# A change to a kernel

A Trainium2 kernel in raw Bass. Each change is traced through the code before it is run; then its result is given, and at the end why.

## The inputs

From the reference program:

~~~python
D_MODEL = 1024
BATCH = 1
SEQ = 512
DEPTH = 2
DEC_BATCH = 1
DEC_SEQ = 32
PAST_LEN = 256
CHUNK = 64
NORM_EPS = 1e-6
A_HEADS = 4
A_DK = 128
A_DV = 128
A_W = A_HEADS * A_DV
A_COLS = 4 * A_W + 2 * A_HEADS
FORGET_BIAS_LO = 3.0
FORGET_BIAS_HI = 6.0
B_HEADS = 8
B_KV = 2
B_GROUP = B_HEADS // B_KV
B_HD = 64
B_W = B_HEADS * B_HD
B_COLS = B_W + 2 * B_KV * B_HD
WINDOW = 128
WIN_CHUNKS = WINDOW // CHUNK
NUM_BUCKETS = 32
REL_MAX_DIST = 256
C_HEADS = 8
C_HD = 64
C_W = C_HEADS * C_HD
C_DECAY_LORA = 64
C_AAA_LORA = 64
C_GATE_LORA = 128
C_COLS = 3 * C_W + C_DECAY_LORA + C_AAA_LORA + C_GATE_LORA
GN_EPS = 64e-5
N_BRANCH = 3
IN_COLS = A_COLS + B_COLS + C_COLS + N_BRANCH * D_MODEL
D_FF = -(-8 * D_MODEL // (3 * 256)) * 256
kernel_name = 'hybrid_streaming_encoder_step'
~~~

The reference program's inputs, by name, type and shape:

~~~text
x_prompt: float32 [1, 512, 1024]
x_sample: float32 [1, 32, 1024]
cache_swa_k: float32 [2, 1, 128, 2, 64]
cache_swa_v: float32 [2, 1, 128, 2, 64]
state_mlstm_c: float32 [2, 1, 4, 128, 128]
state_mlstm_n: float32 [2, 1, 4, 128]
state_mlstm_m: float32 [2, 1, 4]
state_rwkv_s: float32 [2, 1, 8, 64, 64]
state_rwkv_shift: float32 [2, 1, 1, 1792]
w_in: float32 [2, 1024, 7688]
norm_mix_pre: float32 [2, 1024]
norm_mix_post: float32 [2, 1024]
norm_ffn_pre: float32 [2, 1024]
norm_ffn_post: float32 [2, 1024]
a_gate_bias: float32 [2, 8]
a_norm: float32 [2, 512]
rel_bias: float32 [32, 8]
b_sinks: float32 [2, 8]
c_mu: float32 [2, 1792]
c_w0: float32 [2, 512]
c_w_w2: float32 [2, 64, 512]
c_a0: float32 [2, 512]
c_w_a2: float32 [2, 64, 512]
c_w_g2: float32 [2, 128, 512]
c_k_k: float32 [2, 512]
c_k_a: float32 [2, 512]
c_r_k: float32 [2, 512]
c_gn_g: float32 [2, 512]
c_gn_b: float32 [2, 512]
w_branch_a: float32 [2, 512, 1024]
w_branch_b: float32 [2, 512, 1024]
w_branch_c: float32 [2, 512, 1024]
w_out: float32 [2, 1024, 1024]
w_ffn_in: float32 [2, 1024, 5632]
w_ffn_out: float32 [2, 2816, 1024]
~~~

## The kernel

This version passes the check below. Parts that the changes do not touch are left out, as marked.

~~~python
import math
from contextlib import ExitStack
import numpy as np
import concourse.bass as bass
from concourse import mybir
P = 128
D = 1024
TP, TS = 512, 32
T = TP + TS
DEPTH = 2
KD = D // P
A_H, A_W = 4, 512
A_COLS = 4 * A_W + 2 * A_H
B_W, B_HD = 512, 64
B_COLS = 768
C_W, C_H = 512, 8
C_COLS = 1792
CT = C_COLS // P
OFF_B = A_COLS
OFF_C = A_COLS + B_COLS
OFF_G = OFF_C + C_COLS
D_FF = 2816
KF = D_FF // P
WINDOW = 128
CHUNK = 64
NORM_EPS, GN_EPS = 1e-6, 64e-5
HALF = T // 2
SPLIT_C = 256
CW = TP + 1 + TS
# ... lines 30 to 36 stand in the diff
PARAM_ROWS = [("norm_mix_pre", KD), ("norm_mix_post", KD), ("norm_ffn_pre", KD), ("norm_ffn_post", KD),
              ("c_mu", CT), ("state_rwkv_shift", CT), ("a_norm", 4), ("c_w0", 4), ("c_a0", 4), ("c_k_k", 4),
              ("c_k_a", 4), ("c_r_k", 4), ("c_gn_g", 4), ("c_gn_b", 4)]
PARAM_AT, _n = {}, 0
for _name, _rows in PARAM_ROWS:
    PARAM_AT[_name] = _n
    _n += _rows
NPARAM = _n
def group(g):
    return (P, P * g) if g < 4 else (TS, TP)
def shape_constants():
    c = {}
    v = np.zeros((P, 8))
    v[:, 0] = NORM_EPS
    v[:, 1] = GN_EPS
    v[:, 2] = 10 * math.log(2)
    v[:, 3] = 1.0
    c["scalars"] = v
    c["ident"] = np.eye(P)
    c["ones"] = np.ones((P, P))
    c["headones"] = np.kron(np.eye(2), np.ones((64, 64)))
# ... lines 58 to 74 left out
    at, cols, parts = {}, 0, []
    for k, x in c.items():
        at[k] = (cols, x.shape[1])
        cols += x.shape[1]
# ... lines 79 to 90 left out
class Count:
    def __init__(self, sem):
        self.sem, self.value, self.seen = sem, 0, {}
    def inc(self, ins, n=1):
        ins.then_inc(self.sem, n)
        self.value += n
    def wait_next(self, eng, who, n=1):
        self.seen[who] = self.seen.get(who, 0) + n
        eng.wait_ge(self.sem, self.seen[who])
class Lane:
    def __init__(self, eng, chain):
        self.eng, self.chain = eng, chain
    def __call__(self, ins, count=None):
        c = count or self.chain
        c.inc(ins)
        self.eng.wait_ge(c.sem, c.value)
class Bank:
# ... lines 108 to 119 left out
    def filled(self, ins, reader, mark=None):
        self.full[reader].inc(ins)
# ... lines 122 to 130 left out
def weave(items, fillers):
    total = sum(WEIGHT.get(i[0], 1.0) for i in items)
    out, used, at = [], 0, 0.0
    for item in items:
        out.append(item)
        at += WEIGHT.get(item[0], 1.0)
        upto = min(len(fillers), int(at * len(fillers) / total + 1e-6))
        out += fillers[used:upto]
        used = upto
# ... lines 140 to 143 left out
def make_plan():
    plan = [("load_x",)]
    for l in range(DEPTH):
        plan += [("norm_pre", l, 0)]
        plan += [("cols_a", l, 0), ("cols_a", l, 1), ("norm_late", l, 0, 3), ("cols_a", l, 2), ("norm_late", l, 3, 6)]
        plan += [("cols_a", l, 16), ("norm_late", l, 6, 8), ("cols_a", l, 3), ("cols_a", l, 4)]
        plan += [("load_late",)] if l == 0 else []
        plan += [("a_rows", l), ("cols_a", l, 5), ("cols_a", l, 6), ("a_rows_exp", l), ("cols_a", l, 7), ("a_rows_put", l)]
        plan += [("cols_a", l, 8), ("a_rows_get", l), ("bias_put", l), ("cols_a", l, 9), ("a_tokens", l), ("cols_a", l, 10)]
        plan += [("cols_a", l, 11), ("bias_get", l), ("cols_a", l, 12), ("a_log", l, 0), ("cols_a", l, 13)]
        more = [("cols_a", l, j) for j in (14, 15)] + [("cols_b", l, j) for j in range(6)]
# ... lines 155 to 180 left out
        products = []
        for b, m in GATES[:2 * KD]:
            products += [("gate", l, b, m), ("branch", l, b, m)]
        products = products[1:]
        plan += weave(c, products)
# ... lines 186 to 199 left out
GEMMS = {"cols_c": "act", "cols_a": "act", "cols_b": "act", "gate": "act", "branch": "dve", "mix": "act",
# ... lines 201 to 204 left out
def early(s):
    return s[0] == "cols_a" and s[2] in EARLY
def third(s):
    return s[0] == "cols_a" and s[2] == 2 or s[0] == "ffn_gate" and s[2] == 1
# ... lines 209 to 212 left out
def build(nc, a, o):
# ... lines 214 to 222 left out
    rows_dram = nc.dram_tensor("a_rows_kept", (2, A_H, T), F32, kind="Internal").ap()
# ... lines 224 to 226 left out
    def region(nbytes):
        at = base[0]
        base[0] += (nbytes + 63) // 64 * 64
        assert base[0] <= limit, (base[0], limit)
        return at
    def place(name, shape, at, dt=F32):
        n = 4 * int(np.prod(shape[1:]))
        assert at + n <= limit, (name, at + n, limit)
        return nc.alloc_sbuf_tensor_at(name, shape, dt, offset=at)
    def fixed(name, shape, dt=F32):
        return place(name, shape, region(4 * int(np.prod(shape[1:]))), dt)
    cst = fixed("consts", [P, NCONST])
    prm = fixed("params", [P, DEPTH, NPARAM])
    half_w0a0 = fixed("half_w0a0", [P, DEPTH, 8])
    bias_p = fixed("bias_prompt", [P, 4, KEYS])
    bias_s = fixed("bias_sample", [P, 2, KEYS_S])
    lora_at = region(4 * 1024)
    lora = place("lora", [P, 1024], lora_at)
    rstd_c = place("rstd_cols", [P, T], lora_at)
    ffn_t0 = place("ffn_tanh_even", [P, T], lora_at)
    sinks = fixed("sinks", [P, 8])
    gate_bias = fixed("gate_bias", [P, 1])
    m_init = fixed("m_init", [P, 1])
    shift_out = fixed("shift_out", [P, 2 * CT])
    stats = fixed("stats", [P, 64])
    shift_rows = fixed("shift_rows", [2 * CT, P])
    half_an = fixed("half_a_norm", [P, DEPTH, 4])
    mixers_at = region(4 * (2 * P + 2 * 4 * 64))
    kcache = place("b_k_cache", [P, P], mixers_at)
    vcache = place("b_v_cache", [P, P], mixers_at + 4 * P)
    s_nat = place("c_state_natural", [P, 4, 64], mixers_at + 4 * 2 * P)
    s_out = place("c_state_out", [P, 4, 64], mixers_at + 4 * (2 * P + 4 * 64))
    rstd_f = place("rstd_ffn", [P, T], mixers_at)
    x_at = region(4 * KD * T)
    x = place("x", [P, KD, T], x_at)
# ... lines 262 to 270 stand in the diff
    a_work = (craw_at + 4 * 2 * (CW + 1) + 63) // 64 * 64
    acols_at = (limit - 4 * 16 * T) // 64 * 64
    cc = place("c_cols", [P, CT, CW], cc_at)
    c_low = place("c_out_low", [P, 4, CW], cc_at, F32R)
    c_high = place("c_out_high", [P, 4, T], (cc_at + 4 * 4 * CW + 31) // 32 * 32, F32R)
    craw = place("c_raw", [P, 2, CW + 1], craw_at)
    acols = place("a_cols", [P, 16, T], acols_at)
    AK, AV, AO, AQ = 0, 4, 8, 12
    def worker(start):
        at = [start]
        def w(name, shape, dt=F32):
            t = place(name, shape, at[0], dt)
            at[0] += (4 * int(np.prod(shape[1:])) + 31) // 32 * 32
            return t
        w.end = lambda: at[0]
        return w
    w = worker(x_at)
    bq = w("b_queries", [P, 4 * T])
    bkv = w("b_keys_values", [P, 2, T])
    sc_even = w("b_scores_even", [P, 4, KEYS])
    kout = w("b_k_out", [P, 2, P])
    assert w.end() <= x_at + 4 * KD * T
    merged = place("merged", [P, KD, T], x_at)
# ... lines 294 to 322 left out
    gate_c = place("gate_tanh_c", [P, KD, T], a_rb_at)
# ... lines 324 to 332 left out
    sc_odd = place("b_scores_odd", [P, 4, KEYS], g_all_at)
    pt0 = place("b_probsT_first", [P, 512], a_work)
    pt1 = place("b_probsT_second", [P, 512], a_work + 4 * 4 * T)
    n_out = place("a_n_out", [8, P], a_work + 4 * 5 * T)
# ... lines 337 to 352 left out
    squares = place("squares", [P, KD, T], acols_at)
    mixed = place("mixed", [P, KD, T], acols_at + 4 * KD * T)
    rstd = place("rstd", [P, T], a_work)
# ... lines 356 to 360 left out
    ffn_y = place("ffn_y", [P, KD, T], xnh_at)
    sq2 = place("squares_ffn", [P, KD, T], xnh_at + 4 * KD * T)
# ... lines 363 to 372 left out
    y_tok = place("y_tokens", [P, 5, D], arena)
    a_low = place("a_out_low", [P, 4, T], acols_at + 4 * AQ * T, F32R)
    a_high_at = ((a_rb_at + 4 * (2 * 1024 + 2 * 512) + 31) // 32 * 32, (rest + 4 * 4 * T + 31) // 32 * 32)
    assert a_high_at[0] + 4 * 2 * T <= bh_at and a_high_at[1] + 4 * 2 * T <= acols_at + 4 * AQ * T
    a_high_two = [place(f"a_out_high{i}", [P, 2, T], at_, F32R) for i, at_ in enumerate(a_high_at)]
# ... lines 378 to 382 left out
    with ctx:
# ... lines 384 to 395 left out
        landed = [count(f"weights_landed{i}") for i in range(NRAW)]
        high_ready, low_ready = count("w_high_ready"), count("w_low_ready")
        vec_ready = count("w_split_by_dve")
        products = count("products_done")
        emptied = {r: count(f"products_emptied_by_{r}") for r in ("act", "dve")}
        xn_part, xh_ready, xl_ready = count("xn_ready"), count("xn_high_ready"), count("xn_low_ready")
        sq_ready = count("squares_ready")
        chains = {e: count(f"{e}_steps") for e in ("act", "dve", "pe", "pool")}
        ld_const, ld_sample, ld_prm, ld_layer = (count(n) for n in ("consts_in", "x_sample_in", "params_in", "layer_in"))
        ld_prm0 = count("first_params_in")
        ld_first = count("first_consts_in")
        ld_tile = [count(f"x_tile_in{t}") for t in range(4)]
        bias_out, bias_in = count("bias_written"), count("bias_read")
        stored = count("outputs_stored")
        flows = {}
        def flow(name):
            if name not in flows:
                flows[name] = count(name)
            return flows[name]
        units = [s for s in plan if s[0] in GEMMS]
# ... lines 416 to 426 stand in the diff
                if plan[i - 1][0] == "norm_pre":
                    at_ = plan[i - 1]
                ahead[at_] = list(range(made, max(made, upto)))
                made = max(made, upto)
        by_vec = [n for i, s in enumerate(plan) if s[0] == "norm_post" for n in ahead[s]]
        low_no, vec_no = {}, {n: i + 1 for i, n in enumerate(by_vec)}
        for n in range(len(split_units)):
            if n not in vec_no:
                low_no[n] = len(low_no) + 1
        def wait_low(eng, n, half=1):
            if n in vec_no:
                eng.wait_ge(vec_ready.sem, vec_no[n])
            else:
                eng.wait_ge(low_ready.sem, 2 * low_no[n] - 1 + half)
        def half_blocks(s):
            nk = nk_of(s)
            return [slice(0, nk // 2), slice(nk // 2, nk)]
        tiles, reads, held, turn_of = {}, {"act": 0, "dve": 0}, {}, 0
        for s in units:
            key = s[:3] if s[0] == "ffn_out" else s
            if key not in tiles:
                r = reader_of(s)
                reads[r] += 1
                pair = 2 if third(s) else turn_of % 2
                tiles[key] = (pair, r, reads[r], held.get(pair) if pair < 2 else None)
                held[pair] = (r, reads[r])
                turn_of += pair < 2
        def unit_parts(s):
            kind, l = s[0], s[1]
            def cols(src, c0, n=P, m0=0, rows=None):
                v = src[l] if rows is None else src[l, rows[0]:rows[1]]
                nk = v.shape[0] // P
                return ((slice(0, P), slice(0, nk), slice(m0, m0 + n)),
                        v[:, c0:c0 + n].rearrange("(k p) m -> p k m", p=P))
            if kind == "cols_c":
                return [cols(a["w_in"], OFF_C + s[2] * P)]
# ... lines 463 to 469 stand in the diff
                return [cols(a["w_in"], OFF_B + s[2] * P)]
            if kind == "gate":
                return [cols(a["w_in"], OFF_G + s[2] * D + s[3] * P)]
            if kind == "branch":
                c0 = s[3] * P
                if s[2] == 1:
                    v = a["w_branch_b"][l].rearrange("(v m d) n -> v d m n", v=2, d=64)
                    return [((slice(64 * i, 64 * i + 64), slice(0, 4), slice(0, P)), v[i, :, :, c0:c0 + P])
                            for i in range(2)]
                return [cols(a["w_branch_a" if s[2] == 0 else "w_branch_c"], c0)]
            if kind == "mix":
                return [cols(a["w_out"], s[2] * P)]
            if kind == "ffn_gate":
                return [cols(a["w_ffn_in"], s[2] * P)]
            if kind == "ffn_up":
                return [cols(a["w_ffn_in"], D_FF + s[2] * P)]
            k0 = 8 * s[3]
            return [cols(a["w_ffn_out"], s[2] * P, rows=(k0 * P, min(k0 + 8, KF) * P))]
        landed_at = {}
        tot = [0] * NRAW
        for i, s in enumerate(units):
            tot[i % NRAW] += 16 * len(unit_parts(s))
            landed_at[s] = (i % NRAW, tot[i % NRAW])
        def nk_of(s):
            return 4 if s[0] == "branch" else (min(8, KF - 8 * s[3]) if s[0] == "ffn_out" else 8)
# ... lines 495 to 498 left out
        def norm_base(l, w_):
            return KD * (4 * l + w_)
# ... lines 501 to 514 left out
        def _(pe):
            def mm(out, lhsT, rhs, start=True, stop=True):
                return pe.matmul(out, lhsT, rhs, start=start, stop=stop, skip_group_check=True)
            def order_after(ins):
                chains["pe"].inc(ins)
                pe.wait_ge(chains["pe"].sem, chains["pe"].value)
            done_k = {}
            def gemm(s, rh=None, rl=None, rhs=None, first=True, last=True, cut=HALF, wait_k=False, k0=0, nk=8, steps=8):
                ks = range(done_k.get(s, 0), min(nk, done_k.get(s, 0) + steps))
# ... lines 524 to 527 left out
                pair, reader, turn, earlier = tiles[key]
                if s in split_no:
                    slot = split_no[s] % NSPLIT
                    if ks[0] == 0:
                        wait_low(pe, split_no[s], 0)
                else:
                    at, value = landed_at[s]
                    slot = unit_no[s] % NRAW
                    if ks[0] == 0:
                        pe.wait_ge(landed[at].sem, value)
                if first and ks[0] == 0:
                    if earlier:
                        pe.wait_ge(emptied[earlier[0]].sem, earlier[1])
                    if pair == 2:
                        for b in (2, 3):
                            bank[b].claim(pe)
                            bank[b].also = (emptied[reader].sem, turn)
                for k in ks:
                    if s in split_no and k == nk // 2:
                        wait_low(pe, split_no[s])
                    if wait_k:
# ... lines 549 to 555 stand in the diff
                        pieces = [(0, 0, 0, cut), (1, 0, cut, T - cut)]
                        for b, to, at, n in pieces:
                            last_mm = mm(gp[:, 2 * pair + b, to:to + n], wt, act_[:, at:at + n],
                                         start=first and k == 0 and i == 0 and to == 0,
                                         stop=last and k == nk - 1 and i == len(passes) - 1)
                if ks[-1] == nk - 1:
                    products.inc(last_mm)
            unit_at = [0]
            def product(s, steps=8):
                kind = s[0]
                if kind == "branch":
                    l, b, m = s[1:]
                    if b == 0:
                        gemm(s, rh=a_high, rl=a_low, nk=4, steps=steps)
                    elif b == 1:
                        gemm(s, rhs=[bh[:, k, :] for k in range(4)], nk=4, steps=steps)
                    else:
                        gemm(s, rh=c_high, rl=c_low, nk=4, steps=steps)
                else:
                    hi, lo = (uh, ul) if early(s) else (xh, xl)
                    gemm(s, rh=hi, rl=lo, cut=SPLIT_C if kind == "cols_c" or (kind == "cols_b" and s[2] < 4) else HALF,
                         wait_k=s in steps_of, steps=steps)
            def fillable(s):
                return (s[0] in ("cols_b", "cols_c", "gate") or (s[0] == "cols_a" and 12 <= s[2] < 16)
                        or (s[0] == "branch" and s[2] < 2 and s[3] > 0))
            def fill(steps, on=True):
                u = unit_at[0]
                while steps > 0 and u < len(units) and u < unit_at[0] + 1 + on and fillable(units[u]):
                    s = units[u]
# ... lines 585 to 589 left out
            def norm_pre(l, w_):
                pair = units[unit_at[0]:unit_at[0] + 2]
# ... lines 592 to 594 left out
                for k in range(KD):
                    for s in pair:
                        product(s, 1)
                    pe.wait_ge(sq_ready.sem, norm_base(l, w_) + k + 1)
# ... lines 599 to 603 left out
                if w_ == 0:
                    steps_of.add(("cols_a", l, 5))
            def post_sums(l, w_):
                src = squares if w_ == 1 else sq2
# ... lines 608 to 612 left out
            def norm_post(l, w_):
                src = squares if w_ == 1 else sq2
                pe.wait_ge(sq_ready.sem, norm_base(l, w_) + KD)
# ... lines 616 to 820 left out
            def a_chunk(l, g):
                n, at = group(g)
                if g == 0:
                    pe.wait_ge(emptied["act"].sem, tiles[("cols_a", l, 11)][2])
                    pe.wait_ge(emptied["dve"].sem, tiles[("cols_a", l, EARLY[-1])][2])
# ... lines 826 to 885 left out
            def b_shape(c):
                if c == 8:
                    return TS, 2, TP, KEYS_S, P, TS
                nk = CHUNK * min(3, c + 1)
                return CHUNK, 4, CHUNK * c, nk, min(nk, P), max(nk - P, 0)
            def b_scores(l, c):
                n, nt, at, nk, first_n, second_n = b_shape(c)
                keys = ks[:, :] if c == 8 else bkv[:, 0, at + CHUNK - nk:at + CHUNK]
# ... lines 894 to 898 left out
                for i in range(per):
                    for v in range(2):
                        r = slice(64 * v, 64 * v + 64)
                        last = mm(mp[v][:, i * nk:(i + 1) * nk], bq[r, 4 * at + i * P:4 * at + (i + 1) * P], keys[r, :])
                        if i == per - 1:
                            bank[v].filled(last, "dve")
            def b_out(l, c):
                n, nt, at, nk, first_n, second_n = b_shape(c)
# ... lines 907 to 922 left out
                for part in range(2 if second_n else 1):
                    for v in range(2):
                        r = slice(64 * v, 64 * v + 64)
                        w_ = per * P
                        start = at + CHUNK - nk
# ... lines 928 to 932 left out
                        probs = (pt0[0:first_n, v * w_:(v + 1) * w_], pt1[0:second_n, v * w_:(v + 1) * w_])[part]
                        last = mm(mp[2][r, 0:w_], vals, probs, start=part == 0, stop=part == 1 or not second_n)
# ... lines 935 to 948 left out
            for s in plan:
# ... lines 950 to 960 left out
                elif kind in ("cols_c", "cols_a", "cols_b", "gate", "ffn_gate", "ffn_up", "branch"):
# ... lines 962 to 971 left out
                elif kind == "mix":
                    if s[2] == KD - 1:
                        gemm(s, rh=xh, rl=xl, steps=6)
                        post_sums(s[1], 1)
                    gemm(s, rh=xh, rl=xl, wait_k=s[2] == 0)
                elif kind == "ffn_out":
                    l, m, q = s[1:]
                    if m == 0:
                        flow("hidden").wait_next(pe, "pe", nk_of(s))
                    if m == KD - 1 and q == 2:
                        gemm(s, rh=hid_h, rl=hid_l, k0=8 * q, nk=nk_of(s), first=False, steps=3)
                        post_sums(l, 3)
                    gemm(s, rh=hid_h, rl=hid_l, k0=8 * q, nk=nk_of(s), first=q == 0, last=q == 2)
# ... lines 985 to 1000 left out
        def _(act):
# ... lines 1002 to 1004 left out
            def split_high(n):
                s = split_units[n]
                if n >= NSPLIT:
                    act.wait_ge(products.sem, unit_no[split_units[n - NSPLIT]] + 1)
                at, value = landed_at[s]
                act.wait_ge(landed[at].sem, value)
                for ks_ in half_blocks(s):
                    high_ready.inc(fn(wh[:, n % NSPLIT, ks_], wraw[:, unit_no[s] % NRAW, ks_], ACT.Copy))
            def product_done(s):
                act.wait_ge(products.sem, unit_no[s] + 1)
                return tiles[s[:3] if s[0] == "ffn_out" else s][0]
            def load_x():
                for name, rows in PARAM_ROWS:
                    ld_prm0.inc(act.dma_start(prm_rows[PARAM_AT[name]:PARAM_AT[name] + rows, 0, :], param_source(0, name)), 16)
                for t in range(4):
                    bank[3].read(act, "act")
                    step(fn(x[:, 4:8, t * P:(t + 1) * P], mp[3][:].rearrange("p (k n) -> p k n", n=P), ACT.Copy),
                         bank[3].empty["act"])
                bank[1].read(act, "act")
                step(fn(prm[:, 0, :], mp[1][:, 0:NPARAM], ACT.Copy), bank[1].empty["act"])
                flow("x_even").wait_next(act, "act")
            def load_late():
                bank[2].read(act, "act")
                step(fn(prm[:, 1, :], mp[2][:, 0:NPARAM], ACT.Copy), bank[2].empty["act"])
            def log_table():
                step(fn(stats[0:1, 56:57], C("scalars", 3, 1)[0:1], ACT.Ln))
            def factor(dst):
                for b in range(2):
                    bank[b].read(act, "act")
                    step(fn(dst[:, b * HALF:(b + 1) * HALF], mp[b][:, 0:HALF], ACT.Ln, scale=1.0 / D,
                            bias=C("scalars", 0, 1)), bank[b].empty["act"])
                step(fn(dst[:], dst[:], ACT.Exp, scale=-0.5), flow("rstd"))
            def norm_pre(l, w_):
                g0 = PARAM_AT["norm_mix_pre" if w_ == 0 else "norm_ffn_pre"]
                hi = uh if w_ == 0 else xh
                for k in range(KD):
                    if l or w_:
# ... lines 1042 to 1048 stand in the diff
                if w_ == 2:
                    act.wait_ge(flow("c_state_stored").sem, 32 * (l + 1))
                factor(rstd_c if w_ == 0 else rstd_f)
            def norm_late(l, k0, k1):
                for k in range(k0, k1):
                    xn_part.wait_next(act, "act")
                    xh_ready.inc(fn(xh[:, k, :], squares[:, k, :], ACT.Copy))
            def cols_c(s):
                l, j = s[1:]
                i = l * CT + j
                pair = product_done(s)
                if i >= 2:
                    act.wait_ge(flow("c_col").sem, i - 1)
                step(fn(craw[:, j % 2, 1:1 + TP].rearrange("p (b n) -> p b n", b=2),
                        gp[:, 2 * pair:2 * pair + 2, 0:SPLIT_C], ACT.Copy))
                step(fn(craw[:, j % 2, TP + 2:TP + 2 + TS], gp[:, 2 * pair + 1, SPLIT_C:SPLIT_C + TS], ACT.Copy),
                     emptied["act"])
                at = PARAM_AT["state_rwkv_shift"] + j
                step(fn(craw[:, j % 2, TP + 1:TP + 2], prm[:, l, at:at + 1], ACT.Copy), flow("c_raw"))
            def c_shift_out(l):
                bank[0].read(act, "act")
# ... lines 1070 to 1150 left out
            def cols_a(s):
# ... lines 1152 to 1216 left out
            def b_exps(l, c):
                nt = 2 if c == 8 else 4
                nk = KEYS_S if c == 8 else CHUNK * min(3, c + 1)
                sc, s0 = scores[c % 2], 24 * (c % 2)
                flow("b_max").wait_next(act, "act")
                for t in range(nt):
                    step(fn(sc[:, t, 0:nk], sc[:, t, 0:nk], ACT.Exp, bias=stats[:, s0 + 4 + t:s0 + 5 + t],
                            accum_out=stats[:, s0 + 12 + t:s0 + 13 + t]))
                step(fn(stats[:, s0 + 8:s0 + 8 + nt], stats[:, s0 + 8:s0 + 8 + nt], ACT.Exp), flow("b_exp"))
            def b_out(l, c):
                n, nt, at = (TS, 2, TP) if c == 8 else (CHUNK, 4, CHUNK * c)
                nk = KEYS_S if c == 8 else CHUNK * min(3, c + 1)
                bank[2].read(act, "act")
                step(fn(pt0[0:min(nk, P), 0:nt * P], mp[2][0:min(nk, P), 0:nt * P], ACT.Copy), bank[2].empty["act"])
# ... lines 1231 to 1245 left out
            def merge_high(k):
                flow("merged").wait_next(act, "act")
                xh_ready.inc(fn(xh[:, k, :], merged[:, k, :], ACT.Copy, scale=0.5))
            def merge_split(l):
                merge_high(KD - 1)
            for s in plan:
# ... lines 1252 to 1264 left out
                elif kind == "cols_a":
                    if not early(s):
                        cols_a(s)
# ... lines 1268 to 1271 left out
                elif kind == "mix":
                    pair = product_done(s)
                    sq_ready.inc(fn(halves(squares[:, s[2], :]), pair_view(pair), ACT.Square))
# ... lines 1275 to 1284 left out
                elif kind == "ffn_out":
                    if s[3] == 2:
                        pair = product_done(s)
                        sq_ready.inc(fn(halves(sq2[:, s[2], :]), pair_view(pair), ACT.Square))
# ... lines 1289 to 1320 left out
                for n in ahead.get(s, ()) if kind != "norm_post" else ():
                    split_high(n)
        @block.vector
        def _(dve):
            step = Lane(dve, chains["dve"])
            tt, stt, ts = dve.tensor_tensor, dve.scalar_tensor_tensor, dve.tensor_scalar
            MUL, ADD, SUB, MAX, MIN = ALU.mult, ALU.add, ALU.subtract, ALU.max, ALU.min
            def product_done(s):
                dve.wait_ge(products.sem, unit_no[s] + 1)
# ... lines 1330 to 1349 left out
            def step_low(l, w_, k):
                g0 = PARAM_AT["norm_mix_pre" if w_ == 0 else "norm_ffn_pre"]
                hi, lo = (uh, ul) if w_ == 0 else (xh, xl)
                dve.wait_ge(xh_ready.sem, split_base(l, 0 if w_ == 0 else 3) + k + 1)
                step(stt(out=lo[:, k, :], in0=x[:, k, :], scalar=prm[:, l, g0 + k:g0 + k + 1], in1=hi[:, k, :].bitcast(F32),
                         op0=MUL, op1=SUB), xl_ready)
            def norm_pre(l, w_):
                if l == 0 and w_ == 0:
                    for k in range(KD):
                        step_low(l, w_, k)
                else:
                    step_low(l, w_, KD - 1)
            def norm_late(l, k0, k1):
                g0 = PARAM_AT["norm_mix_pre"]
                def low(k):
                    dve.wait_ge(xh_ready.sem, split_base(l, 1) + k + 1)
                    step(tt(xl[:, k, :], squares[:, k, :], xh[:, k, :].bitcast(F32), SUB), xl_ready)
                for k in range(k0, k1):
                    step(stt(out=squares[:, k, :], in0=x[:, k, :], scalar=prm[:, l, g0 + k:g0 + k + 1], in1=rstd_c[:],
                             op0=MUL, op1=MUL), xn_part)
                    if k > k0:
                        low(k - 1)
                low(k1 - 1)
            def split_both(n):
                s = split_units[n]
# ... lines 1375 to 1384 stand in the diff
                after = (l, 2) if w_ == 1 else (l + 1, 0)
                for n in ahead[("norm_post", l, w_)]:
                    split_both(n)
                flow("rstd").wait_next(dve, "dve")
                if w_ == 1:
                    dve.wait_ge(flow("x_back").sem, 16 * (l + 1))
                def scaled(k):
                    step(stt(out=tmp[:, k, :], in0=src[:, k, :], scalar=prm[:, l, g0 + k:g0 + k + 1], in1=rstd[:],
                             op0=MUL, op1=MUL))
                scaled(0)
                for k in range(KD):
                    step(tt(x[:, k, :], x[:, k, :], tmp[:, k, :], ADD), flow("x_new"))
                    if k + 1 < KD:
                        scaled(k + 1)
                        if after[0] < DEPTH:
                            step_low(*after, k)
            def cols_a(s):
                l, j = s[1:]
                if j == EARLY[0]:
                    flow("rstd").wait_next(dve, "dve")
                pair = product_done(s)
# ... lines 1406 to 1413 left out
            def cols_c(s):
# ... lines 1415 to 1418 left out
                raw, d = craw[:, j % 2, :], cc[:, j, :]
                step(dve.tensor_copy(view(shift_out[:], [[CT, 2]], j), view(raw, [[TS + 1, 2]], TP)),
                     flow("shift_cols") if j == CT - 1 else None)
                step(tt(d, raw[:, 0:CW], raw[:, 1:CW + 1], SUB))
                mu = PARAM_AT["c_mu"] + j
                step(stt(out=cc[:, j, :], in0=d, scalar=prm[:, l, mu:mu + 1], in1=raw[:, 1:CW + 1], op0=MUL, op1=ADD),
                     flow("c_col"))
            C1 = -0.5 * math.exp(-0.5)
            def c_prep(l, g):
# ... lines 1428 to 1446 left out
                step(tt(f4(decay_log), f4(cum), f4(decay_log), SUB), flow("c_cum"))
# ... lines 1448 to 1480 left out
            def c_gram(l, g):
# ... lines 1482 to 1491 left out
                for r in rows:
# ... lines 1493 to 1495 left out
                    step(tt(it_, eye, it_, SUB))
# ... lines 1497 to 1506 left out
            def c_level(l, g, k):
# ... lines 1508 to 1514 left out
                for b, dst in ((3, inv), (2, invT)):
# ... lines 1516 to 1518 left out
                    for r in rows:
                        d = dst[r, 0:ni, 0:L]
                        step(tt(d, d, by_head(b, r), SUB), bank[b].empty["dve"] if r is rows[-1] else None)
# ... lines 1522 to 1554 left out
            def c_out_low(f):
                flow("c_out_high").wait_next(dve, "dve")
                step(tt(c_low[:, f, 0:T], cc[:, f, 0:T], c_high[:, f, 0:T].bitcast(F32), SUB), flow("c_h") if f == 3 else None)
# ... lines 1558 to 1575 left out
            def a_rows(l):
# ... lines 1577 to 1581 left out
                step(tt(r_lf[q, :], r_in[q, :], r_wk[q, :], SUB))
# ... lines 1583 to 1587 left out
                step(tt(r_g[q, :], r_f[q, :], r_m[q, :], SUB))
                step(dve.memset(rows3[0:68, :], 0.0))
                step(tt(rows3[q, :], r_li[q, :], r_f[q, :], SUB))
# ... lines 1591 to 1600 left out
            def a_tokens(l):
                dve.wait_ge(products.sem, unit_no[("cols_a", l, EARLY[-1])] + 1)
# ... lines 1603 to 1608 left out
            def a_log(l, g):
                n, at = group(g)
                if g == 0:
                    dve.wait_ge(flow("a_spread").sem, 32 * (l + 1))
                    flow("a_cols_t").wait_next(dve, "dve")
                    dve.wait_ge(emptied["act"].sem, tiles[("cols_a", l, 11)][2])
# ... lines 1615 to 1650 left out
            def a_scale(l):
# ... lines 1652 to 1655 left out
                dve.wait_ge(emptied["act"].sem, tiles[("cols_a", l, 15)][2])
# ... lines 1657 to 1666 left out
            def a_out_low(l):
                for h in range(4):
                    flow("a_out_high").wait_next(dve, "dve")
                    step(tt(a_low[:, h, :], acols[:, AQ + h, :], a_high[:, h].bitcast(F32), SUB), flow("a_h") if h == 3 else None)
# ... lines 1671 to 1679 left out
            def b_scores(l, c):
                nt, nk = b_shape(c)
# ... lines 1682 to 1688 left out
                for v in range(2):
                    bank[v].read(dve, "dve")
                    bias = bias_s[:, v:v + 1, :] if c == 8 else bias_p[:, 2 * v:2 * v + 2, KEYS - nk:KEYS]
                    step(stt(out=sc[:, per * v:per * v + per, 0:nk], in0=mp[v][:, 0:per * nk].rearrange("p (i k) -> p i k", k=nk),
                             scalar=B_HD ** -0.5, in1=bias, op0=MUL, op1=ADD), bank[v].empty["dve"])
                sink = sinks[:, 4:4 + nt] if c == 8 else sinks[:, 0:nt]
                step(dve.tensor_reduce(col(0), sc[:, 0:nt, 0:nk], AX.X, MAX))
                step(tt(col(0), col(0), sink, MAX))
                step(tt(col(2), sink, col(0), SUB))
                step(ts(col(1), col(0), -1.0, None, MUL), flow("b_max"))
            def b_normalise(c):
                nt, nk = b_shape(c)
# ... lines 1701 to 1705 left out
                step(tt(sc[:, 0:nt, 0:nk], sc[:, 0:nt, 0:nk], view(stats[:], [[1, nt], [0, nk]], s0 + 20), MUL),
                     flow("b_probs"))
            def b_out(l, c):
                nt, nk = b_shape(c)
                if nk > P:
                    bank[3].read(dve, "dve")
                    step(dve.tensor_copy(pt1[0:nk - P, 0:nt * P], mp[3][0:nk - P, 0:nt * P]), bank[3].empty["dve"])
# ... lines 1713 to 1728 left out
            def merge_low(l, k):
                dve.wait_ge(xh_ready.sem, split_base(l, 2) + k + 1)
                step(stt(out=xl[:, k, :], in0=merged[:, k, :], scalar=0.5, in1=xh[:, k, :].bitcast(F32),
                         op0=MUL, op1=SUB), xl_ready)
            def hidden_low(j):
                flow("hidden_high").wait_next(dve, "dve")
                step(tt(hid_l[:, j, :], ffn_p[:, j % 2, :], hid_h[:, j, :].bitcast(F32), SUB), flow("hidden"))
            for s in plan:
# ... lines 1737 to 1747 left out
                elif early(s):
                    cols_a(s)
# ... lines 1750 to 1777 left out
                elif kind == "mix" or (kind == "ffn_out" and s[3] == 2):
                    sq, m, w_ = (squares, s[2], 1) if kind == "mix" else (sq2, s[2], 3)
                    if 0 < m < KD - 1:
                        dve.wait_ge(sq_ready.sem, norm_base(l, w_) + m + 1)
                        step(tt(sq[:, 0, :], sq[:, 0, :], sq[:, m, :], ADD), flow("squares_added") if m == KD - 2 else None)
                elif kind in ("cols_a", "cols_b", "gate", "ffn_out", "store_y", "a_rows_exp", "c_state_out",
                              "c_rsqrt", "a_rows_put", "a_rows_get", "bias_put", "bias_get",
                              "a_state_out", "a_state_put", "b_put", "c_shift_put", "c_state_put"):
                    pass
                else:
                    {"c_prep": c_prep, "c_gram": c_gram, "c_level": c_level, "c_chain": c_chain, "c_finish": c_finish,
                     "c_scale": c_scale, "c_keys": c_keys, "c_scaled": c_scaled, "a_norm": a_norm,
                     "c_gate_in": c_gate_in, "c_variance": c_variance,
                     "a_chunk_out": a_chunk_out, "a_out": a_out, "a_scale": a_scale,
                     "a_rows": a_rows, "a_chunk": a_chunk, "a_tokens": a_tokens, "a_out_split": a_out_low, "a_log": a_log, "b_values": b_values, "b_scores": b_scores,
                     "b_out": b_out}[kind](*s[1:])
        @block.sync
        def _(sp):
            with nc.allow_non_contiguous_dma(reason="small vectors"):
                def put(c, dst, src):
                    c.inc(sp.dma_start(dst, src), 16)
                put(ld_first, cst[:, 0:FIRST], consts_dram[:, 0:FIRST])
                for t in range(4):
# ... lines 1801 to 1811 stand in the diff
                        free_raw(u - NRAW)
                    for (ps, ks_, ms), src in unit_parts(s):
                        put(landed[u % NRAW], wraw[ps, u % NRAW, ks_, ms], src)
                for s in units[0:NRAW]:
                    load_unit(s)
                put(ld_prm, table[:], a["rel_bias"])
                put(ld_prm, bucket[:], bucket_dram)
                for name, rows in PARAM_ROWS:
                    put(ld_prm, prm_rows[PARAM_AT[name]:PARAM_AT[name] + rows, 1, :], param_source(1, name))
                put(ld_const, cst[:, FIRST:], consts_dram[:, FIRST:])
                def bias_put():
                    flow("bias_line").wait_next(sp, "sp")
                    put(bias_out, bias_dram.rearrange("h (q n) -> h q n", n=256), view(bias_line[:], [[0, 64], [1, 256]]))
                def bias_get():
                    bias_out.wait_next(sp, "sp", 16)
                    h0 = bias_dram
                    for hh in range(2):
                        for t in range(4):
                            head = 4 * (t // 2) + 2 * (t % 2) + hh
                            src = bass.AP(tensor=h0.tensor, offset=h0.offset + head * 64 * 256 + 63,
                                          ap=[[255, 64], [1, KEYS]])
                            put(bias_in, bias_p[64 * hh:64 * hh + 64, t, :], src)
                    for kv in range(2):
                        for m in range(4):
                            src = bass.AP(tensor=h0.tensor, offset=h0.offset + (4 * kv + m) * 64 * 256 + 63,
                                          ap=[[255, TS], [1, KEYS_S]])
                            put(bias_in, bias_s[TS * m:TS * m + TS, kv, :], src)
                def vec(ap):
                    return ap.rearrange("(n u) -> n u", u=1)
                for s in plan:
                    kind, l = s[0], s[1] if len(s) > 1 else 0
                    if kind in GEMMS and unit_no[s] + NRAW < len(units):
                        load_unit(units[unit_no[s] + NRAW])
                    if kind == "norm_late" and s[2] == 0:
                        sp.wait_ge(sq_ready.sem, KD * (4 * l + 1))
                        put(flow("x_kept"), x_dram, x[:].rearrange("p k t -> p (k t)"))
                        if l > 0:
                            sp.wait_ge(products.sem, unit_no[("mix", l - 1, 0)] + 1)
                            sp.wait_ge(flow("b_stored").sem, 96 * l)
# ... lines 1851 to 1868 left out
                    if kind == "c_shift_put":
                        flow("shift_rows").wait_next(sp, "sp")
# ... lines 1871 to 1873 left out
                    if kind == "c_state_put":
                        bank[3].wait_emptied(sp, ("c_state", l, s[2]))
                        put(flow("c_state_stored"),
                            o["p_rwkv_s" if s[2] == 3 else "s_rwkv_s"][l, 0].rearrange("(p q) i j -> (q i) p j", q=2), s_out[:])
                    if kind == "mix" and s[2] == 2:
                        sp.wait_ge(products.sem, unit_no[("mix", l, 0)] + 1)
                        sp.wait_ge(flow("x_kept").sem, 16 * (l + 1))
                        put(flow("x_back"), x[:].rearrange("p k t -> p (k t)"), x_dram)
                    if kind == "a_rows_put":
                        if l > 0:
                            sp.wait_ge(flow("a_spread").sem, 32 * l)
                        sp.wait_ge(products.sem, unit_no[("cols_a", l, EARLY[-1])] + 1)
                        sp.wait_ge(emptied["dve"].sem, tiles[("cols_a", l, EARLY[-1])][2])
# ... lines 1887 to 1891 left out
                        flow("a_inter").wait_next(sp, "sp")
                        put(flow("a_rows_out"), rows_dram[0], r_g[0:4, :])
                        put(flow("a_rows_out"), rows_dram[1], r_in[0:4, :])
                    if kind == "a_rows_get":
                        flow("a_rows_out").wait_next(sp, "sp", 32)
                        for i, dst in enumerate((g_all, in_all)):
                            put(flow("a_spread"), dst[:], bass.AP(tensor=rows_dram.tensor, offset=rows_dram.offset + i * A_H * T,
                                                                  ap=[[0, P], [T, A_H], [1, T]]))
                    if kind == "a_state_put":
                        bank[3].wait_emptied(sp, ("a_n", l))
# ... lines 1902 to 1907 left out
                    if kind == "b_put":
                        bank[2].wait_emptied(sp, ("b_values", l))
# ... lines 1910 to 1912 left out
                        put(done, pk, kout[:, 0, :])
                        put(done, pv, va[:, 3, :])
                        sp.wait_ge(flow("b_cache_in").sem, 32 * (l + 1))
                        put(done, sk_[0:WINDOW - TS], kcache[TS:P, :])
                        put(done, sv[0:WINDOW - TS], vcache[TS:P, :])
                        put(done, sk_[WINDOW - TS:], kout[0:TS, 1, :])
                        put(done, sv[WINDOW - TS:], va[0:TS, 4, :])
                for half in range(2):
                    c0 = slice(512 * half, 512 * half + 512)
                    bank[half].wait_emptied(sp, ("y", half))
                    for t in range(4):
                        put(stored, o["y_prompt"][0, t * P:(t + 1) * P, c0], y_tok[:, t, c0])
                    put(stored, o["y_sample"][0][:, c0], y_tok[0:TS, 4, c0])
                for c in (stored, flow("shift_stored"), flow("c_state_stored"), flow("a_state_stored"), flow("b_stored")):
                    sp.wait_ge(c.sem, c.value)
        @block.gpsimd
        def _(pool):
            step = Lane(pool, chains["pool"])
            def low_part(s):
                n = split_no[s]
# ... lines 1933 to 1939 stand in the diff
                flow("c_ss").wait_next(pool, "pool")
                step(pool.tensor_tensor(gv(scratch, n), cc[:, 0:4, at:at + n],
# ... lines 1942 to 1948 stand in the diff
                    c_keys(*s[1:])
                for n in ahead.get(s, ()) if s[0] != "norm_post" else ():
                    low_part(split_units[n])
_INS = ['x_prompt', 'x_sample', 'cache_swa_k', 'cache_swa_v', 'state_mlstm_c', 'state_mlstm_n', 'state_mlstm_m',
        'state_rwkv_s', 'state_rwkv_shift', 'w_in', 'norm_mix_pre', 'norm_mix_post', 'norm_ffn_pre', 'norm_ffn_post',
        'a_gate_bias', 'a_norm', 'rel_bias', 'b_sinks', 'c_mu', 'c_w0', 'c_w_w2', 'c_a0', 'c_w_a2', 'c_w_g2', 'c_k_k',
        'c_k_a', 'c_r_k', 'c_gn_g', 'c_gn_b', 'w_branch_a', 'w_branch_b', 'w_branch_c', 'w_out', 'w_ffn_in', 'w_ffn_out']
_STATES = [("swa_k", (DEPTH, 1, WINDOW, 2, 64)), ("swa_v", (DEPTH, 1, WINDOW, 2, 64)), ("mlstm_c", (DEPTH, 1, 4, P, P)),
           ("mlstm_n", (DEPTH, 1, 4, P)), ("mlstm_m", (DEPTH, 1, 4)), ("rwkv_s", (DEPTH, 1, 8, 64, 64)),
           ("rwkv_shift", (DEPTH, 1, 1, C_COLS))]
_OUTS = ([("y_prompt", (1, TP, D)), ("y_sample", (1, TS, D))] + [("p_" + n, s) for n, s in _STATES]
         + [("s_" + n, s) for n, s in _STATES])
def kernel(**inputs):
    import concourse.bacc as _bacc
    from concourse.bass_utils import run_bass_kernel_spmd as _run
    nc = _bacc.Bacc("TRN2", target_bir_lowering=False, num_devices=1)
    arrays, a, o = {}, {}, {}
    for name in _INS:
        v = np.ascontiguousarray(inputs[name])
        arrays[f"in_{name}"] = v
# ... lines 1969 to 1974 left out
~~~

## The check

Each version is built for the chip and then run in the instruction-level simulator with its race detector on. The run must end, and the outputs must be finite and agree with the reference within bounds. A version can fail by a data race, a semaphore race, a deadlock, NaN or inf, wrong values, a read of memory that it has not written, or a refusal by the build. The simulator fills memory that was never written with NaN and refuses most reads of bytes that still belong to an earlier tile.

## Change 1, to the kernel above

~~~diff
--- before.py
+++ after.py
@@ -30,7 +30,7 @@
 Y_CUT = 273
 KEYS = WINDOW + CHUNK
 KEYS_S = WINDOW + TS
-NRAW, NSPLIT = 3, 3
+NRAW, NSPLIT = 5, 4
 GROUPS = 5
 C_KEPT = 6
 VW = 130
@@ -262,9 +262,10 @@
     xnh_at = region(2 * 4 * KD * T)
     xh = place("xn_high", [P, KD, T], xnh_at, F32R)
     xl = place("xn_low", [P, KD, T], xnh_at + 4 * KD * T, F32R)
-    wraw = fixed("w_raw", [P, NRAW, 8, P])
+    wraw_at = region(4 * NRAW * 8 * P)
+    wraw = place("w_raw", [P, NRAW, 8, P], wraw_at)
     wh = fixed("w_high", [P, NSPLIT, 8, P], F32R)
-    wl = fixed("w_low", [P, NSPLIT, 8, P], F32R)
+    wl = place("w_low", [P, NRAW, 8, P], wraw_at, F32R)
     arena = base[0]
     cc_at = arena
     craw_at = (cc_at + 4 * CT * CW + 63) // 64 * 64
@@ -416,11 +417,11 @@
         unit_no = {s: i for i, s in enumerate(units)}
         split_units = [s for s in units if not unsplit(s)]
         split_no = {s: i for i, s in enumerate(split_units)}
-        ahead, made = {}, 3
+        ahead, made = {}, 4
         for i, s in enumerate(plan):
             if s[0] in GEMMS:
                 u = unit_no[s]
-                upto = sum(unit_no[t] <= u + (3 if s in split_no else 2) for t in split_units)
+                upto = sum(unit_no[t] <= u + 4 for t in split_units)
                 at_ = s
                 if plan[i + 1][0] == "norm_post":
                     at_ = plan[i + 1]
@@ -463,7 +464,7 @@
             if kind == "cols_a":
                 if s[2] < 16:
                     return [cols(a["w_in"], s[2] * P)]
-                return [cols(a["w_in"], 4 * A_W, A_H, 0), cols(a["w_in"], 4 * A_W + A_H, A_H, 32)]
+                return [cols(a["w_in"], 4 * A_W, 32, 0), cols(a["w_in"], 4 * A_W + A_H, 96, 32)]
             if kind == "cols_b":
                 if s[2] < 4:
                     return [cols(a["w_in"], OFF_B + s[2] * 64, 64, 0), cols(a["w_in"], OFF_B + 256 + s[2] * 64, 64, 64)]
@@ -549,7 +550,7 @@
                         xl_ready.wait_next(pe, "pe")
                     if rhs is None:
                         passes = [(wh[:, slot, k], rh[:, k0 + k]), (wh[:, slot, k], rl[:, k0 + k]),
-                                  (wl[:, slot, k], rh[:, k0 + k])]
+                                  (wl[:, unit_no[s] % NRAW, k], rh[:, k0 + k])]
                     else:
                         passes = [(wraw[:, slot, k], rhs[k])]
                     for i, (wt, act_) in enumerate(passes):
@@ -1042,7 +1043,7 @@
                         flow("x_new").wait_next(act, "act")
                     xh_ready.inc(fn(hi[:, k, :], x[:, k, :], ACT.Copy, scale=prm[:, l, g0 + k:g0 + k + 1]))
                     sq_ready.inc(fn(squares[:, k, :], x[:, k, :], ACT.Square))
-                    if l == 0 and w_ == 0 and k < 3:
+                    if l == 0 and w_ == 0 and k < 4:
                         split_high(k)
                     if k == KD - 2:
                         log_table()
@@ -1375,10 +1376,10 @@
                 dve.wait_ge(products.sem, unit_no[split_units[n - NSPLIT]] + 1)
                 at, value = landed_at[s]
                 dve.wait_ge(landed[at].sem, value)
-                nk, slot = nk_of(s), n % NSPLIT
-                raw = wraw[:, unit_no[s] % NRAW, 0:nk]
-                step(dve.tensor_copy(wh[:, slot, 0:nk], raw))
-                step(tt(wl[:, slot, 0:nk], raw, wh[:, slot, 0:nk].bitcast(F32), SUB), vec_ready)
+                nk, slot, high = nk_of(s), unit_no[s] % NRAW, n % NSPLIT
+                raw = wraw[:, slot, 0:nk]
+                step(dve.tensor_copy(wh[:, high, 0:nk], raw))
+                step(tt(wl[:, slot, 0:nk], raw, wh[:, high, 0:nk].bitcast(F32), SUB), vec_ready)
             def norm_post(l, w_):
                 g0 = PARAM_AT["norm_mix_post" if w_ == 1 else "norm_ffn_post"]
                 src, tmp = (mixed, squares) if w_ == 1 else (ffn_y, sq2)
@@ -1801,11 +1802,7 @@
                     put(ld_tile[t], x_tok[:, t, :], a["x_prompt"][0, t * P:(t + 1) * P, :])
                 put(ld_sample, x_tok[0:TS, 4, :], a["x_sample"][0])
                 def free_raw(u):
-                    s = units[u]
-                    if s in split_no:
-                        wait_low(sp, split_no[s])
-                    else:
-                        sp.wait_ge(products.sem, unit_no[s] + 1)
+                    sp.wait_ge(products.sem, u + 1)
                 def load_unit(s):
                     u = unit_no[s]
                     if u >= NRAW:
@@ -1933,7 +1930,7 @@
                 slot = unit_no[s] % NRAW
                 for half, ks_ in enumerate(half_blocks(s)):
                     pool.wait_ge(high_ready.sem, 2 * low_no[n] - 1 + half)
-                    low_ready.inc(pool.tensor_tensor(wl[:, n % NSPLIT, ks_], wraw[:, slot, ks_],
+                    low_ready.inc(pool.tensor_tensor(wl[:, slot, ks_], wraw[:, slot, ks_],
                                                      wh[:, n % NSPLIT, ks_].bitcast(F32), ALU.subtract))
             def c_keys(l, g):
                 n, at, nch, L = c_group(g)
@@ -1942,7 +1939,7 @@
                                         view(prm[:, l, PARAM_AT["c_r_k"]:], [[1, 4], [0, n]]), ALU.mult))
                 flow("c_kprime").wait_next(pool, "pool")
                 step(pool.tensor_tensor(scratch[:, 0:4 * n], scratch[:, 0:4 * n], kprime[:, 0:4 * n], ALU.mult), flow("c_rk"))
-            for n in range(3):
+            for n in range(4):
                 low_part(split_units[n])
             for s in plan:
                 if s[0] == "c_keys":
~~~

### Trace

1. The hunks, in order.
- `NRAW, NSPLIT` go from 3, 3 to 5, 4: ring depths of `wraw` and `wh`, and the number of `landed` semaphores.
- `wl` is placed at `wraw_at`, with `NRAW` slots.
- `made` starts at 4. `upto` counts split units with number at most u+4.
- `cols_a` 16 loads 32 and 96 columns instead of 4 and 4.
- The third PE pass reads `wl[:, unit_no[s] % NRAW, k]`.
- ACT performs four splits inside the first `norm_pre`.
- `split_both` on DVE uses the raw slot for `wl` and `n % NSPLIT` for `wh`.
- `free_raw` waits for `products` at u+1 in every case.
- Pool writes `wl[:, slot, ks_]`; its prologue makes four low parts.

2. Space. One slot is 8*128*4 = 4096 bytes per partition. Before: 3+3+3 = 9 slots, 36864 bytes. After: 5+4 = 9 slots, 36864 bytes. Every size is a multiple of 64, so `arena = base[0]` does not move, and no later placement or assertion changes.

3. Does the alias destroy raw data that is still needed? ACT makes a half with `high_ready.inc(fn(wh[...ks_], wraw[...ks_]))`. Pool waits `2 * low_no[n] - 1 + half` before it subtracts that half. For low_no 1, half 0 waits for 1 and half 1 waits for 2. While Pool overwrites k 0..3, ACT may read k 4..7, which are disjoint bytes. The subtraction reads and writes the same element positions at the same size, so each element is read before it is replaced. The operands are SBUF on GpSimd, which is legal. The fp32 `tensor_tensor` on DVE has no two-port mode, so the split-access hazard of the Trainium skill's Vector page does not arise there.

4. DVE's version: `step(dve.tensor_copy(wh[:, high, 0:nk], raw))` waits for its own completion through `Lane`, and only then is `raw` overwritten. `vec_ready` follows the write. Both reads of raw come before its destruction.

5. Does PE index the same slots? The writers use `unit_no[s] % NRAW` for low and `n % NSPLIT` for high; PE uses `slot = split_no[s] % NSPLIT` for `wh` and `unit_no[s] % NRAW` for `wl`. Units 0, 4 and 5 use raw slots 0, 4 and 0. The unsplit branch still reads `wraw[:, slot, k]` with slot `unit_no[s] % NRAW`. No low part is written over an unsplit unit, since low parts go only to slots of split units that are live. PE waits for low half 0 before k 0 and half 1 at `k == nk // 2`; for a six-block `ffn_out` the halves are 0:3 and 3:6, and the second wait is at k 3. This agrees.

6. Can a DMA overwrite a slot too early? The load of unit u+5 follows `sp.wait_ge(products.sem, u + 1)`. `products.inc(last_mm)` sits on the last matmul of the unit, and the Trainium skill's TensorE page states that matmuls complete in program order. That product followed the low wait, which followed the high copy. All readers and in-place writers of slot u%5 are therefore ordered before the DMA. The old wait on the low part would have been too weak now that PE reads `wl` from the raw slot; it has been replaced.

7. Landed semaphores. Slot 0 is incremented for unit 0 (16), then unit 5. Unit 5's increments are issued only after product 0, which comes after all waits for unit 0. Unit 3 adds 32 for its two parts, and `16 * len(unit_parts(s))` still counts two. No two loads share a semaphore in flight except the parts of one unit, where the full total is awaited.

8. High ring reuse. Split n waits for the product of split n-4 in both `split_high` and `split_both`. Split 4 waits for product 0; that product waited for the low part that read `wh` slot 0. The first four have no earlier occupant. The write is ordered.

9. Is any split asked for before its weights can land? After item u, ACT wants at most unit u+4. That load is issued at item u-1, when SP has seen product u-1. For u = 0 it is in `units[0:NRAW]`, units 0 to 4. Among u+1..u+4 at most four units are split, so n-4 is a split unit numbered at most u. If u is unsplit, n-4 lies before u. The wait never names a future product.

10. The placement at `norm_pre` is sharper: u is the unit after it, so ACT may await product u there. PE's `norm_pre` executes `product(s, 1)` for the pair through all eight k. ACT has already given all `xh` parts and DVE gives the last `xl`, so product u finishes inside that item. In the first layer `k < 4` makes splits 0..3, `made` is 4, and the next is n = 4 awaiting product 0. Pool's `range(4)` matches. The wait is met.

11. At `norm_post`, u is the final `mix` or `ffn_out`. Earlier items reached u+3, leaving the new split u+4 to DVE. Its wait names product u at the latest, which PE completes before its own `norm_post`. `by_vec`, `low_no` and `vec_no` are derived from the new `ahead`, so the counters follow it.

12. Does the stronger SP wait close a cycle? At plan item u SP now halts until product u. The printed later SP services include `x_back` after mix 2, used by DVE in `norm_post`; `a_rows_get`, used by `a_log`; and the c-state store, used before the factor in `norm_pre` 2. Each consumer lies after the SP item in the plan, so product u does not need them. PE fills ahead by at most a unit or two; unit u+1 was loaded at item u-4 and split at item u-3. No cycle appears. Some plan and SP lines are left out and are not judged.

13. Unit 3, `cols_a` 16, occupies raw slot 3, which had no earlier data with five slots. Splitting reads all 128 columns. The two parts now write 0:32 from w_in columns 2048..2079 and 32:128 from 2052..2147. Columns 0..3 and 32..35 still hold the two required groups, and w_in extends past 2056 + 768. All columns are written, so no NaN enters. The additional product rows hold finite values in place of products of stale weights.

14. Other partial units: `branch` writes four k blocks and `nk_of` gives 4; the last `ffn_out` writes rows 2048..2815, six blocks, and reads six. `cols_b` below 4 fills 0:64 and 64:128. None reads a fresh gap.

15. Weighing. The riskiest new access is the in-place low part in `wraw` beside the DMA refill, closed by `sp.wait_ge(products.sem, u + 1)`. The second is the unfilled part of slot 3, closed by the 32 and 96 column loads. Space is unchanged and every look-ahead wait points backwards. No fault is found in the printed lines; the remaining doubt lies in omitted SP and plan lines. The forecast is a pass.

Verdict before the run: it passes the check (chance of passing: 87 in 100).

### Result

The version passed the check. It also gave the right result on a Trainium2 chip.

## Why change 1 passed

A near version read memory that it had not written, or went out of bounds:

~~~text
RuntimeError: Attempt to read data for sbuf tensor w_raw_72 (id: 29) accessed memory that's potentially conflicting with
  - w_low_74 (line 235, 
~~~

From that version to this one:

~~~diff
--- before.py
+++ after.py
@@ -465,5 +465,5 @@
                 if s[2] < 16:
                     return [cols(a["w_in"], s[2] * P)]
-                return [cols(a["w_in"], 4 * A_W, A_H, 0), cols(a["w_in"], 4 * A_W + A_H, A_H, 32)]
+                return [cols(a["w_in"], 4 * A_W, 32, 0), cols(a["w_in"], 4 * A_W + A_H, 96, 32)]
             if kind == "cols_b":
                 if s[2] < 4:
@@ -1811,6 +1811,4 @@
                         put(landed[u % NRAW], wraw[ps, u % NRAW, ks_, ms], src)
                 for s in units[0:NRAW]:
-                    if s[0] == "cols_a" and s[2] == 16:
-                        flow("slot_cleared").wait_next(sp, "sp")
                     load_unit(s)
                 put(ld_prm, table[:], a["rel_bias"])
@@ -1942,5 +1940,4 @@
                 flow("c_kprime").wait_next(pool, "pool")
                 step(pool.tensor_tensor(scratch[:, 0:4 * n], scratch[:, 0:4 * n], kprime[:, 0:4 * n], ALU.mult), flow("c_rk"))
-            step(pool.memset(wraw[:, 3], 0.0), flow("slot_cleared"))
             for n in range(4):
                 low_part(split_units[n])
~~~

The easiest place to break was the narrow unit `("cols_a", l, 16)`. `split_high` and the Pool subtraction (in layer 1, `split_both`) take all 128 columns of its slot, but the old parts loaded only `A_H` + `A_H` = 8. With `wl` placed at `wraw_at`, the other 120 columns can belong to an earlier unit's `w_low`. `cols(a["w_in"], 4 * A_W, 32, 0), cols(a["w_in"], 4 * A_W + A_H, 96, 32)` rewrites 32 + 96 = 128 columns under the name `w_raw` on every load. It keeps the needed groups at 0..3 and 32..35.

The near version kept the 8-column loads and cleared `wraw[:, 3]` once. That serves layer 0, where the unit is number 3. In layer 1 the unit's slot, which need not be slot 3, has already held low parts and nothing clears it. The message, a read of `w_raw` conflicting with `w_low`, fits that full-width raw read, likely DVE's split of this unit in layer 1; the message prints neither the reader nor the slot. The rule, that the simulator refuses most reads of bytes last written under another tensor's name, comes from the message and the stated check.

Elsewhere the printed loads cover all the blocks and columns that the raw reads take, though a `branch` or the last `ffn_out` part fills only part of its slot. Refilling is ordered by `sp.wait_ge(products.sem, u + 1)`, since PE's last read of `wl` precedes that increment.

The trace in hindsight. The forecast was right. Step 13 decided the case on the near version's point: 2048..2079 and 2052..2147 are 32 + 96 = 128 columns. It traced slot 3 in layer 0 and asked only about NaN, not about layer 1, where leftover `w_low` bytes are the danger; its full-width load closes that too. Steps 3 to 6 close the in-place overwrite and the refill. Step 15 ranked the refill above the column gap, while the near version broke at the gap. Steps 10 to 12 rested partly on left-out plan, PE and SP lines; the pass and the chip result settle their deadlock doubt for this program. The near version on a chip: not run.

To carry over. When a derived ring is laid over its source ring, find each unit whose load covers less of the slot than its readers take, and check every reuse, not only the first, for a full rewrite under the name that is read. Check also that the refill waits for the last reader of the derived data.
